# A change to a kernel

A Trainium2 kernel in raw Bass. Each change is traced through the code before it is run; then its result is given, and at the end why.

## The inputs

From the reference program:

~~~python
D_MODEL = 1024
BATCH = 1
SEQ = 1024
DEPTH = 1
N_META = 16
EPS = 1e-6
MLA_HEADS = 8
MLA_NOPE = 64
MLA_ROPE = 32
MLA_V = 64
Q_LORA = 384
KV_LORA = 256
ROPE_BASE = 10000.0
Q_BLOCK = 128
MLA_WIDTH = MLA_HEADS * MLA_V
HG_HEADS = 4
HG_DK = 128
HG_DV = 128
HG_CHUNK = 64
HG_FWIDTH = HG_HEADS * HG_DK
HG_WIDTH = HG_HEADS * HG_DV
N_GROUPS = 8
EXPERTS_PER_GROUP = 8
N_EXPERTS = N_GROUPS * EXPERTS_PER_GROUP
TOP_K = 2
D_EXPERT = 256
MOE_BLOCK = 128
IN_SIZES = (Q_LORA, KV_LORA, MLA_ROPE, HG_FWIDTH, HG_FWIDTH, HG_WIDTH, HG_WIDTH, D_MODEL, D_MODEL)
D_IN = sum(IN_SIZES)
kernel_name = 'hybrid_mla_hgrn2_hiermoe_block'
_drawn_inputs = setup_inputs
def setup_inputs(seed: int = 0) -> dict:
    key = jax.random.key(seed)
    ks = jax.random.split(key, 24)
    f32 = jnp.float32
    def nrm(k, shape, scale):
        return jax.random.normal(k, shape, f32) * scale
    def gain(k, shape):
        return 1.0 + 0.02 * jax.random.normal(k, shape, f32)
    return {
        'x': nrm(ks[0], (BATCH, SEQ, D_MODEL), 1.0),
        'meta_tokens': nrm(ks[1], (N_META, D_MODEL), 1.0),
        'attn_norm': gain(ks[2], (DEPTH, D_MODEL)),
        'w_in': nrm(ks[3], (DEPTH, D_MODEL, D_IN), D_MODEL ** -0.5),
        'q_norm': gain(ks[4], (DEPTH, Q_LORA)),
        'w_uq': nrm(ks[5], (DEPTH, Q_LORA, MLA_HEADS * (MLA_NOPE + MLA_ROPE)), Q_LORA ** -0.5),
        'kv_norm': gain(ks[6], (DEPTH, KV_LORA)),
        'w_ukv': nrm(ks[7], (DEPTH, KV_LORA, MLA_HEADS * (MLA_NOPE + MLA_V)), KV_LORA ** -0.5),
        'lb_table': nrm(ks[8], (DEPTH + 1, HG_FWIDTH), 0.5),
        'hg_norm': gain(ks[9], (DEPTH, HG_WIDTH)),
        'w_br_mla': nrm(ks[10], (DEPTH, MLA_WIDTH, D_MODEL), MLA_WIDTH ** -0.5),
        'w_br_hgrn': nrm(ks[11], (DEPTH, HG_WIDTH, D_MODEL), HG_WIDTH ** -0.5),
        'b_gate': nrm(ks[12], (DEPTH, 2, D_MODEL), 0.02),
        'w_out': nrm(ks[13], (DEPTH, D_MODEL, D_MODEL), D_MODEL ** -0.5),
        'ffn_norm': gain(ks[14], (DEPTH, D_MODEL)),
        'w_group': nrm(ks[15], (DEPTH, D_MODEL, N_GROUPS), D_MODEL ** -0.5),
        'b_group': nrm(ks[16], (DEPTH, N_GROUPS), 0.01),
        'w_route': nrm(ks[17], (DEPTH, D_MODEL, N_EXPERTS), D_MODEL ** -0.5),
        'b_route': nrm(ks[18], (DEPTH, N_EXPERTS), 0.01),
        'w1': nrm(ks[19], (DEPTH, N_EXPERTS, D_MODEL, D_EXPERT), D_MODEL ** -0.5),
        'w3': nrm(ks[20], (DEPTH, N_EXPERTS, D_MODEL, D_EXPERT), D_MODEL ** -0.5),
        'w2': nrm(ks[21], (DEPTH, N_EXPERTS, D_EXPERT, D_MODEL), D_EXPERT ** -0.5),
        'final_norm': gain(ks[22], (D_MODEL,)),
    }
def setup_inputs(seed=0):
    import zlib
    import numpy as np
    out = dict(_drawn_inputs(seed))
    spreads = {}
    factors = {'attn_norm': 3.287,
     'q_norm': 8.0,
     'kv_norm': 8.0,
     'hg_norm': 15.547,
     'b_gate': 6.649,
     'b_group': 36.88,
     'b_route': 39.944,
     'final_norm': 7.975,
     'ffn_norm': 8.0,
     'w_group': 2.729,
     'w_route': 2.915,
     'w1': 2.715}
    for name, (base, spread) in spreads.items():
        noise = np.random.default_rng([zlib.crc32(name.encode()), seed]).standard_normal(out[name].shape)
        drawn = base * np.exp(spread * noise) if base else spread * noise
        out[name] = __import__('jax').numpy.asarray(drawn.astype(out[name].dtype))
    for name, factor in factors.items():
        out[name] = (out[name] * factor).astype(out[name].dtype)
    return out
~~~

## The kernel

This version passes the check below. Parts that the changes do not touch are left out, as marked.

~~~python
from contextlib import ExitStack
import numpy as np
import concourse.bass as bass
from concourse import mybir
F32 = mybir.dt.float32
F32R = mybir.dt.float32r
I32 = mybir.dt.int32
U32 = mybir.dt.uint32
ACT = mybir.ActivationFunctionType
ALU = mybir.AluOpType
AX = mybir.AxisListType
P = 128
D = 1024
DK = D // P
SEQ = 1024
TT = SEQ // P
META = 16
NT = SEQ + META
EPS = 1e-6
QL, KVL, ROPE = 384, 256, 32
NOPE, VD, HEADS = 64, 64, 8
QH = NOPE + ROPE
HG = 4
# ... lines 24 to 27 left out
C_HQ = C_KPE + ROPE
# ... lines 29 to 35 left out
CAP = 64
NBUF = 7
XB = 3
PAIRS = EXPERTS // 2
# ... lines 40 to 46 stand in the diff
        self.eng, self.sem, self.base, self.k = eng, sem, 0, 0
    def mark(self, ins):
        ins.then_inc(self.sem, 1)
        self.k += 1
    def link(self, ins):
        self.mark(ins)
        self.eng.wait_ge(self.sem, self.base + self.k)
# ... lines 54 to 61 left out
class Ctx:
    def __init__(self, a, out):
        self.x, self.meta_tokens, self.attn_norm, self.w_in = a["x"], a["meta_tokens"], a["attn_norm"], a["w_in"]
# ... lines 65 to 78 left out
    def sem(name):
        made.append(nc.alloc_semaphore(name=name))
        return made[-1]
# ... lines 82 to 87 left out
def mm3(pe, out, lh, ll, rh, rl, start, stop):
    pe.matmul(out, lh, rh, start=start, stop=False)
    pe.matmul(out, lh, rl, start=False, stop=False)
    return pe.matmul(out, ll, rh, start=False, stop=stop)
def project_part(nc, g, sem):
    NCH = SEQ // CH
    NB = 2 * DK
    with ExitStack() as ph:
        sb = lambda n, s, d=F32: ph.enter_context(nc.sbuf_tensor(n, s, d))
        with ExitStack() as early:
            sx = lambda n, s: early.enter_context(nc.sbuf_tensor(n, s, F32))
            qs, ks, qd = sx("h_qs", [P, SEQ]), sx("h_ks", [P, SEQ]), sx("h_qd", [P, SEQ])
            gt = [sx(f"h_gt{b}", [P, SEQ]) for b in range(2)]
            S = sx("h_S", [P, 8, P])
        cqh, cql = sb("h_cqh", [P, 3, SEQ], F32R), sb("h_cql", [P, 3, SEQ], F32R)
        f, k, lf, bb, d1, q = (sb(f"h_{n}", [P, NT]) for n in ("f", "k", "lf", "b", "d1", "q"))
        with ExitStack() as early:
            sx = lambda n, s: early.enter_context(nc.sbuf_tensor(n, s, F32))
            kd, vt, ot, v = sx("h_kd", [P, NT]), sx("h_vt", [P, NT]), sx("h_ot", [P, TT, P]), sx("h_v", [P, TT + 1, P])
        ckh, ckl = sb("h_ckh", [P, 2, NT], F32R), sb("h_ckl", [P, 2, NT], F32R)
        sb("h_rest", [P, 96])
        w = [sb(f"h_w{b}", [P, DK, P]) for b in range(2)]
        wh = [sb(f"h_wh{b}", [P, DK, P], F32R) for b in range(2)]
        wl = [sb(f"h_wl{b}", [P, DK, P], F32R) for b in range(2)]
        lb_raw, lb, oml, hgain = sb("h_lb_raw", [P, 2, HG]), sb("h_lb", [P, HG]), sb("h_oml", [P, HG]), sb("h_hgain", [P, HG])
        lbd, lgain = sb("h_lbd", [P, HG]), sb("h_lgain", [P, 5])
        bias = sb("h_bias", [P, NB])
        dec = sb("h_dec", [P, NCH])
        ss, st = sb("h_ss", [P, TT]), sb("h_st", [P, 2, TT + 1])
        with ExitStack() as early:
            sx = lambda n, s: early.enter_context(nc.sbuf_tensor(n, s, F32))
            reset, sg = sx("h_reset", [P, NT]), [sx(f"h_sg{b}", [P, SEQ]) for b in range(2)]
# ... lines 120 to 122 left out
        right = lambda n, sh: g.qkv.enter_context(nc.sbuf_tensor(n, sh, F32, side="right"))
        g.QT, g.KT = right("QT", [QH, HEADS, SEQ]), right("KT", [QH, HEADS, NT])
        g.V = right("V", [P, HEADS, TT + 1, VD])
        on = vt[:, 0:SEQ]
# ... lines 127 to 133 stand in the diff
        rope_q = [bb, d1]
        x_in = [sem(f"h_x_in{n}") for n in range(TT + 1)]
        warm_ok, lbd_ok = sem("h_warm_ok"), sem("h_lbd_ok")
        gain_in, meta_in, cst_in, bias_in = sem("h_gain_in"), sem("h_meta_in"), sem("h_cst_in"), sem("h_bias_in")
        sum_ok, root_ok, u_ok, u_tr, uh_ok, ul_ok = (sem("h_sum_ok"), sem("h_root_ok"), sem("h_u_ok"), sem("h_u_tr"),
# ... lines 139 to 144 stand in the diff
            sem("h_sig_g"), sem("h_g_ok"))
        e_ok, m_ok, vtr, v_ok, ktr, kdn_ok, s0_mm, s0_ok = (
            sem("h_e_ok"), sem("h_m_ok"), sem("h_vtr"), sem("h_v_ok"), sem("h_ktr"), sem("h_kdn_ok"), sem("h_s0_mm"),
# ... lines 148 to 154 left out
        raw_ok, p_ok, ns_ok, ms_mm, nr_ok, n_ok, nh_ok, nl_ok = (
# ... lines 156 to 162 left out
        kv_src = g.w_ukv[0].rearrange("(j p) (h c) -> p j h c", p=P, h=HEADS)
        NORM_TILES, NORM_SIZE, NORM_COLS = (range(0, 3), range(3, 5)), (QL, KVL), ([(0, 512), (512, 512)], THIRDS)
        NORM_HI, NORM_LO = (cqh, ckh), (cql, ckl)
# ... lines 166 to 172 stand in the diff
        JOBS = [(kind, r) for r in range(HG) for kind in "fiqg"] + [("c", n) for n in range(3)] + [("k", n) for n in range(2)] \
            + [("p", 0)] + [("s", n) for n in range(NB)] + [("R", 0), ("V", 0), ("K", 0), ("N", 0), ("N", 1)]
        COL = {"f": C_HF, "i": C_HI, "q": C_HQ, "g": C_HG, "s": C_GM, "c": C_CQ, "k": C_CKV, "p": C_KPE}
        LAT, GATE = 4 * HG, 4 * HG + 6
# ... lines 177 to 180 left out
        at_piece = [sum(len(cols_of(m)) for m in range(J)) for J in range(len(JOBS) + 1)]
        PIECES = [(J, n) for n in range(3) for J in range(2)] + [(J, n) for J in range(2, len(JOBS)) for n in range(len(cols_of(J)))]
        spot = {piece: p for p, piece in enumerate(PIECES)}
        ended = lambda J: spot[J, len(cols_of(J)) - 1] + 1
        PER_BLOCK, LAST_BLOCK = 20, 30
        ORDER = [0, TT, 1, 2, 3, 4, 5, 6, 7]
# ... lines 187 to 189 left out
        loaded = lambda J: 16 * sum(parts.get(JOBS[m][0], 1) for m in range(J % 2, J + 1, 2))
        def used(t, J):
            kind = JOBS[J][0]
            if kind == "p":
                return t[J % 2][:, :, 0:ROPE]
# ... lines 195 to 200 stand in the diff
        g.made, g.keys_done = mm, ended(JOBS.index(("K", 0)))
        g.heads_done = ended(N_TILES[1])
        g.hi_ok, g.lo_ok, g.hk_ok, g.hv_ok, g.hn_ok, g.rope_out, g.sg_out, g.low_ok, g.low_all = (
            hi_ok, lo_ok, hk_ok, hv_ok, hn_ok, rope_out, sg_out, wl_ok, len(JOBS))
        first_half = lambda B: {11: 1, 13: 2} if B == 0 else {
            2 * (at_piece[J] - at_piece[4 * B]) + 1: J for J in (range(4 * B, 4 * B + 4) if B < HG else range(LAT, GATE))}
        def sync(sp):
            def load_x(n):
                rows, col = place(ORDER[n])
                if rows == META:
                    sp.dma_start(x[n][0:META, :], g.meta_tokens).then_inc(x_in[n], 16)
                else:
                    sp.dma_start(x[n], g.x[0, col - META:col - META + P, :]).then_inc(x_in[n], 16)
            def load_w(J):
                kind, r = JOBS[J]
                flat = w[J % 2][:, :, :].rearrange("p j n -> p (j n)")
                if kind == "p":
                    sp.dma_start(w[J % 2][:, :, 0:ROPE], w_src[:, :, C_KPE:C_KPE + ROPE]).then_inc(w_in[J % 2], 16)
# ... lines 219 to 225 left out
                else:
                    part = q_src[:, :, :, NOPE:QH] if kind == "R" else q_src[:, :, 4 * r:4 * r + 4, 0:NOPE]
                    size = HEADS * ROPE
# ... lines 229 to 243 stand in the diff
                sp.dma_start(hgain[:, :], g.hg_norm[0].rearrange("(h p) -> p h", p=P)).then_inc(cst_in, 16)
            with nc.allow_non_contiguous_dma(reason="a small bias turned once"):
                sp.dma_start(bias[:, :], g.b_gate[0].rearrange("a (j p) -> p (a j)", p=P)).then_inc(bias_in, 16)
                sp.dma_start(lgain[:, 0:3], g.q_norm[0].rearrange("(j p) -> p j", p=P)).then_inc(bias_in, 16)
                sp.dma_start(lgain[:, 3:5], g.kv_norm[0].rearrange("(j p) -> p j", p=P)).then_inc(bias_in, 16)
            for J in range(2, len(JOBS)):
                sp.wait_ge(wl_ok, J - 1)
                load_w(J)
                if J == HEAD - 2:
                    sp.wait_ge(nl_ok, 2)
                    for c in range(4):
                        sp.dma_start(cos[c * ROPE:(c + 1) * ROPE, :], g.rope_cos).then_inc(rope_in, 16)
                        sp.dma_start(sin[c * ROPE:(c + 1) * ROPE, :], g.rope_sin).then_inc(rope_in, 16)
            sp.wait_ge(kpe_ok, 1)
            for h in range(HEADS):
                sp.dma_start(g.KT[NOPE:QH, h, :], kpe[0:ROPE, :]).then_inc(rope_out, 16)
            for r in range(2):
                sp.wait_ge(rq_ok, r + 1)
                for c in range(4):
                    sp.dma_start(g.QT[NOPE:QH, 4 * r + c, :], rope_q[r][c * ROPE:(c + 1) * ROPE, 0:SEQ]).then_inc(rope_out, 16)
            sp.wait_ge(rope_out, 32 * HEADS)
        def gpsimd(pool):
            pool.memset(g.ident[:, :], 0.0).then_inc(consts, 1)
            pool.memset(g.ones[:, :], 1.0).then_inc(consts, 1)
            pool.memset(g.eps[:, :], EPS).then_inc(consts, 1)
# ... lines 269 to 276 left out
            pool.memset(reset[:, META:NT:CH], 0.0).then_inc(cst, 1)
            pool.memset(reset[:, 0:1], 0.0).then_inc(cst, 1)
            cv = causal[:, :].rearrange("p (c t) -> p c t", t=CH)
            ov = g.ones[:, :].rearrange("p (c t) -> p c t", t=CH)
# ... lines 281 to 295 left out
        def scalar(act):
            def sums(n):
                rows, _ = place(ORDER[n])
# ... lines 299 to 307 stand in the diff
                act.activation(g.uTh[:, :, col:col + rows], turned_u(n, rows), ACT.Copy).then_inc(uh_ok, 1)
            def split(J):
                if J >= 2:
                    act.wait_ge(mm, ended(J - 2))
                act.wait_ge(w_in[J % 2], loaded(J))
                act.activation(used(wh, J), used(w, J), ACT.Copy).then_inc(wh_ok, 1)
            def piece(J, n):
# ... lines 315 to 321 stand in the diff
                        act.wait_ge(b_ok, 3 * r)
                    act.activation(f[:, c:c + m], src, ACT.Sigmoid).then_inc(sig_f, 1)
                elif kind == "i":
                    if r >= 2:
                        act.wait_ge(lo_ok, 2 * (r - 1))
                    act.activation(vt[:, c:c + m], src, ACT.Copy).then_inc(vt_ok, 1)
                elif kind == "q":
                    act.activation(q[:, c:c + m], src, ACT.Sigmoid).then_inc(sig_q, 1)
                elif kind == "g":
                    act.activation(gt[r % 2][:, c:c + m], src, ACT.Sigmoid).then_inc(sig_g, 1)
                elif kind in "ck":
                    j = r if kind == "c" else 3 + r
                    if j == 1:
                        act.wait_ge(m_ok, 4 * (HG - 1) + 2)
                    act.activation(raw[j][:, c:c + m], src, ACT.Copy).then_inc(raw_ok, 1)
                elif kind == "p":
                    if n == 0:
                        act.wait_ge(m_ok, 4 * HG)
                    act.activation(kpe[0:ROPE, c:c + m], bank(p % 3, 0, m, ROPE), ACT.Copy).then_inc(pp_ok, 1)
                elif kind == "s":
                    if r >= 2:
                        act.wait_ge(sg_out[r % 2], 16 * (r // 2))
                    act.activation(sg[r % 2][:, c:c + m], src, ACT.Sigmoid, bias=bias[:, r:r + 1]).then_inc(sg_ok, 1)
                elif kind == "V":
                    rows = P if n < TT else META
                    if n == 0:
                        act.wait_ge(sg_out[0], 16 * (NB // 2))
                        act.wait_ge(sg_out[1], 16 * (NB // 2))
                    act.activation(g.V[0:rows, :, n, :], bank(p % 3, 0, 512, rows).rearrange("p (h c) -> p h c", h=HEADS),
                                   ACT.Copy).then_inc(hv_ok, 1)
                elif kind in "KN":
                    head = 2 * (n // 3) if kind == "K" else 4 * r + 2 * (n // 2)
                    for b in range(2):
                        src = g.ps[NOPE * b:NOPE * (b + 1), (p % 3) * 512:(p % 3) * 512 + m]
                        if kind == "K":
                            act.activation(g.KT[0:NOPE, head + b, c:c + m], src, ACT.Copy).then_inc(hk_ok, 1)
                        else:
                            act.activation(g.QT[0:NOPE, head + b, c:c + m], src, ACT.Copy, scale=SCALE).then_inc(hn_ok, 1)
            def root(z):
                for n, (c, m) in enumerate(NORM_COLS[z]):
                    act.wait_ge(ms_mm, 2 * z + n + 1)
                    act.activation(rt[:, c:c + m], bank(3 + n, 0, m), ACT.Sqrt, scale=1.0 / NORM_SIZE[z],
                                   bias=g.eps[:, :]).then_inc(nr_ok, 1)
# ... lines 365 to 378 left out
            def decays(r):
                act.wait_ge(b_ok, 3 * r + 3)
                act.activation(kd[:, :], lf[:, :], ACT.Exp).then_inc(e_ok, 1)
                act.activation(ks[:, :], d1[:, 0:SEQ], ACT.Exp, scale=-1.0).then_inc(e_ok, 1)
                act.activation(qs[:, :], d1[:, 0:SEQ], ACT.Exp).then_inc(e_ok, 1)
                act.activation(qd[:, :], bb[:, META:NT], ACT.Exp).then_inc(e_ok, 1)
                act.activation(dec[:, :], bb[:, META + CH - 1:NT:CH], ACT.Exp).then_inc(e_ok, 1)
            def values(r):
                for y in range(2):
                    act.wait_ge(vtr, 3 * r + y + 1)
                    act.activation(v[:, 4 * y:4 * y + 4, :], bank((RB, ZB)[y]).rearrange("p (t c) -> p t c", t=4),
                                   ACT.Copy).then_inc(v_ok, 1)
# ... lines 391 to 406 stand in the diff
            for B in range(HG + 1):
                r = B - 1
                splits = first_half(B)
                for s in range(PER_BLOCK if B < HG else LAST_BLOCK):
                    if s == 0 and r >= 0:
# ... lines 412 to 415 left out
                        act.activation(S[:, 0, :], bank(ZB, 0, P), ACT.Copy).then_inc(s0_ok, 1)
                        piece(4 * r + 3, 1)
                    if s % 2 == 0 and s > 0:
# ... lines 419 to 425 stand in the diff
                        high_o(r - 1, s // 2 - 1)
                    if s in splits and splits[s] % 4 != 3 or s in splits and B == HG:
                        split(splits[s] + 1)
# ... lines 429 to 431 left out
                    if s == 16:
                        if r >= 0:
                            act.wait_ge(sq_ok, TT * r + TT)
                            act.activation(ss[:, :], ss[:, :], ACT.Sqrt, scale=1.0 / P, bias=g.eps[:, :]).then_inc(rt_ok, 1)
                        if B < HG:
                            split(4 * B + 4)
# ... lines 438 to 441 left out
            piece(*piece_at(HG, LAST_BLOCK // 2 - 1))
            for n in range(NB):
                split(GATE + n + 1)
                piece(GATE + n, 0)
                if n in (2, 6):
                    root(n // 4)
                piece(GATE + n, 1)
                if n in (4, 8):
                    high_n(n // 4 - 1)
            for J in range(HEAD, len(JOBS)):
                if J + 1 < len(JOBS):
                    split(J + 1)
                if JOBS[J][0] != "R":
                    for n in range(len(cols_of(J))):
                        piece(J, n)
# ... lines 457 to 459 left out
                            g.first_expos(act)
        def vector(dve):
# ... lines 462 to 469 stand in the diff
                dve.scalar_tensor_tensor(out=u[n % 2][0:rows, :], in0=x[n][0:rows, :], scalar=st[0:rows, 1, n:n + 1],
                                         in1=gain[0:rows, :], op0=ALU.mult, op1=ALU.mult).then_inc(u_ok, 1)
            def low_u(n):
                rows, col = place(ORDER[n])
                dve.wait_ge(uh_ok, n + 1)
                dve.tensor_tensor(g.uTl[:, :, col:col + rows], turned_u(n, rows), g.uTh[:, :, col:col + rows].bitcast(F32),
                                  ALU.subtract).then_inc(ul_ok, 1)
            def low(J):
                dve.wait_ge(wh_ok, J + 1)
                low_part = wh[J % 2][:, :, ROPE:2 * ROPE] if JOBS[J][0] == "p" else used(wl, J)
                dve.tensor_tensor(low_part, used(w, J), used(wh, J).bitcast(F32), ALU.subtract).then_inc(wl_ok, 1)
            def forget(r):
                dve.wait_ge(sig_f, 3 * r + 3)
                c.link(dve.tensor_scalar(f[:, :], f[:, :], oml[:, r:r + 1], lb[:, r:r + 1], ALU.mult, ALU.add))
                dve.tensor_scalar(k[:, :], f[:, :], -1.0, 1.0, ALU.mult, ALU.add).then_inc(f_ok, 1)
            def cumulate(r):
                dve.wait_ge(lf_ok, r + 1)
                dve.tensor_tensor_scan(bb[:, :], reset[:, :], lf[:, :], 0.0, ALU.mult, ALU.add).then_inc(b_ok, 1)
            def differences(r):
                dve.wait_ge(b_ok, 3 * r + 1)
                bv, dv1, dv2 = chunked(bb), chunked(d1, 0), chunked(lf)
                c.mark(dve.tensor_tensor(dv1, bv, bv[:, :, CH // 2 - 1:CH // 2].to_broadcast([P, NCH, CH]), ALU.subtract))
                dve.tensor_tensor(dv2, bv[:, :, CH - 1:CH].to_broadcast([P, NCH, CH]), bv, ALU.subtract).then_inc(b_ok, 1)
                dve.tensor_tensor(lf[:, 0:META], bb[:, META - 1:META].to_broadcast([P, META]), bb[:, 0:META],
# ... lines 494 to 503 left out
            def decayed(r):
# ... lines 505 to 507 left out
                dve.tensor_tensor(ks[:, :], ks[:, :], k[:, META:NT], ALU.mult).then_inc(m_ok, 1)
# ... lines 509 to 516 left out
            def states(r, t):
# ... lines 518 to 520 left out
                for ci in range(4):
# ... lines 522 to 527 left out
                    dve.scalar_tensor_tensor(out=S[:, (n + 1) % 8, :], in0=S[:, n % 8, :], scalar=dec[:, n:n + 1],
                                             in1=bank(KVB(ci), 0, P), op0=ALU.mult, op1=ALU.add).then_inc(s_ok, 1)
# ... lines 530 to 548 left out
            def squares_n(z):
# ... lines 550 to 552 left out
                for j in NORM_TILES[z]:
                    dve.wait_ge(raw_ok, sum(len(cols_of(LAT + m)) for m in range(j + 1)))
# ... lines 555 to 557 left out
                    else:
                        c.link(dve.tensor_tensor(sq_part[:, 0:width], one, one, ALU.mult))
                        ins = dve.tensor_tensor(sq[:, 0:width], sq[:, 0:width], sq_part[:, 0:width], ALU.add)
# ... lines 561 to 564 left out
            def normed_n(z):
# ... lines 566 to 568 left out
                for j in NORM_TILES[z]:
                    one = raw[j][:, 0:width]
                    ins = dve.scalar_tensor_tensor(out=one, in0=one, scalar=lgain[:, j:j + 1], in1=rt[:, 0:width],
# ... lines 572 to 574 left out
            def low_n(z):
                width = NORM_HI[z].shape[2]
                dve.wait_ge(ns_ok, 2)
                for j in NORM_TILES[z]:
                    dve.wait_ge(nh_ok, j + 1)
                    hi, lo = (t[z][:, j - NORM_TILES[z][0], :] for t in (NORM_HI, NORM_LO))
                    ins = dve.tensor_tensor(lo, raw[j][:, 0:width], hi.bitcast(F32), ALU.subtract)
                    if j == NORM_TILES[z][-1]:
                        ins.then_inc(nl_ok, 1)
            def rotated_q(n):
# ... lines 585 to 588 left out
                src = bank(p % 3)
                at_pos = slice(META + cols.start, META + cols.stop)
                dve.wait_ge(mm, p + 1)
                c.mark(dve.stream_shuffle(out=turned_q[:, cols], in_=src, mask=SWAP))
                c.link(dve.scalar_tensor_tensor(out=rope_q[r][:, cols], in0=src, scalar=SCALE, in1=cos[:, at_pos], op0=ALU.mult,
                                                op1=ALU.mult))
                dve.sem_inc(hr_ok, 1)
                c.link(dve.scalar_tensor_tensor(out=turned_q[:, cols], in0=turned_q[:, cols], scalar=SCALE, in1=sin[:, at_pos],
                                                op0=ALU.mult, op1=ALU.mult))
                ins = dve.tensor_tensor(rope_q[r][:, cols], rope_q[r][:, cols], turned_q[:, cols], ALU.add)
# ... lines 599 to 602 left out
            def summed_p(n):
                c0, m = cols_of(LAT + 5)[n]
                at_bank = spot[LAT + 5, n] % 3 * 512
                dve.wait_ge(pp_ok, n + 1)
                dve.tensor_tensor(kpe[0:ROPE, c0:c0 + m], kpe[0:ROPE, c0:c0 + m],
                                  g.ps[ROPE:2 * ROPE, at_bank:at_bank + m], ALU.add).then_inc(p_ok, 1)
            def rotated_k():
                dve.wait_ge(p_ok, 3)
                dve.wait_ge(rq_ok, 2)
                rows = slice(0, ROPE)
                c.link(dve.stream_shuffle(out=turned_q[rows, :], in_=kpe[rows, :], mask=SWAP))
# ... lines 614 to 629 stand in the diff
            dve.wait_ge(lb_ok, 1)
            c.link(dve.tensor_scalar(oml[:, :], lb[:, :], -1.0, 1.0, ALU.mult, ALU.add))
            for B in range(HG + 1):
                r = B - 1
                splits = first_half(B)
                for s in range(PER_BLOCK if B < HG else LAST_BLOCK):
# ... lines 636 to 651 left out
                    if s in splits and splits[s] % 4 != 3 or s in splits and B == HG:
                        low(splits[s] + 1)
# ... lines 654 to 679 left out
            for n in range(NB):
                low(GATE + n + 1)
# ... lines 682 to 687 left out
            for J in range(HEAD, len(JOBS)):
                if J + 1 < len(JOBS):
                    low(J + 1)
                if J == HEAD:
                    for n in range(4):
                        rotated_q(n)
                    rotated_k()
        def tensor(pe):
# ... lines 696 to 708 stand in the diff
                    pe.wait_ge(sig_f, 3 * r + n)
                elif kind == "i":
                    pe.wait_ge(vt_ok, 3 * r + n)
                elif kind == "q":
                    pe.wait_ge(q_ok, 2 * r + n)
# ... lines 714 to 720 stand in the diff
                    pe.wait_ge(sg_ok, 2 * r + n)
                elif kind == "R":
                    pe.wait_ge(hr_ok, n)
# ... lines 724 to 729 left out
            def half(J, n, y):
# ... lines 731 to 735 left out
                col, m = cols_of(J)[n]
                if cols_of(J) is REAL:
                    col += META
# ... lines 739 to 748 stand in the diff
            def head_piece(J, n):
                kind, r = JOBS[J]
                p = at_piece[J] + n
                c, m = cols_of(J)[n]
                cleared(p)
                hi, lo = (t[J % 2][:, :, :].rearrange("p j n -> p (j n)") for t in (wh, wl))
                if kind == "V":
                    rows = P if n < TT else META
                    for j in range(2):
                        last = mm3(pe, bank(p % 3, 0, 512, rows), ckh[:, j, n * P:n * P + rows], ckl[:, j, n * P:n * P + rows],
                                   hi[:, j * 512:(j + 1) * 512], lo[:, j * 512:(j + 1) * 512], j == 0, j == 1)
                elif kind == "K":
                    for j in range(2):
                        cols = slice(j * 512 + n // 3 * P, j * 512 + n // 3 * P + P)
                        last = mm3(pe, bank(p % 3, 0, m), hi[:, cols], lo[:, cols], ckh[:, j, c:c + m], ckl[:, j, c:c + m],
                                   j == 0, j == 1)
                else:
                    for j in range(3):
                        cols = slice(j * 256 + n // 2 * P, j * 256 + n // 2 * P + P)
                        last = mm3(pe, bank(p % 3, 0, m), hi[:, cols], lo[:, cols], cqh[:, j, c:c + m], cql[:, j, c:c + m],
                                   j == 0, j == 2)
                last.then_inc(mm, 1)
            def sums_n(z):
                pe.wait_ge(ns_ok, z + 1)
                for n, (c, m) in enumerate(NORM_COLS[z]):
                    if z:
                        pe.wait_ge(nr_ok, 2)
                    pe.matmul(bank(3 + n, 0, m), g.ones[:, :], sq[:, c:c + m], start=True, stop=True).then_inc(ms_mm, 1)
# ... lines 777 to 802 left out
            def result(r, t):
# ... lines 804 to 807 left out
                for ci in range(4):
                    n = 4 * t + ci
                    pe.matmul(g.ps[ci * CH:(ci + 1) * CH, OB * 512:OB * 512 + P], qd[:, n * CH:(n + 1) * CH], S[:, n % 8, :],
# ... lines 811 to 816 stand in the diff
                    for t in range(4):
                        tt = 4 * y + t
                        last = pe.transpose(bank((RB, ZB)[y], t * P, P), vt[:, META + tt * P:META + (tt + 1) * P], g.ident[:, :])
                    last.then_inc(vtr, 1)
                pe.transpose(bank(AB, 0, P, META), vt[:, 0:META], g.ident[:, :]).then_inc(vtr, 1)
            def turn_results(r, y):
# ... lines 823 to 827 left out
                for t in range(4):
                    last = pe.transpose(bank(RB, t * P, P), ot[:, 4 * y + t, :], g.ident[:, :])
                last.then_inc(otr, 1)
            def slot(B, s):
# ... lines 832 to 852 left out
                if B < HG:
                    if s == 16:
                        turn_values(B)
# ... lines 856 to 865 stand in the diff
                    J, n = piece_at(B, s // 2)
# ... lines 867 to 874 stand in the diff
                for y in range(2):
                    half(GATE + n, y, 0)
                    half(GATE + n, y, 1)
# ... lines 878 to 885 left out
def attention_part(nc, g, sem):
    with ExitStack() as ph:
        sb = lambda n, s, d=F32: ph.enter_context(nc.sbuf_tensor(n, s, d))
# ... lines 889 to 893 left out
        rest_p, rest_T = sb("t_rest_p", [P, NT]), sb("t_rest_T", [P, TT + 1, P])
        mask_r, warm = sb("t_mask_r", [P, META]), sb("t_warm", [P, 1])
        negmax, total, inv = sb("t_negmax", [P, 3]), sb("t_total", [P, 3]), sb("t_inv", [P, 3])
        zeroed, mask_in, rest_ok, warm_ok = sem("t_zeroed"), sem("t_mask_in"), sem("t_rest_ok"), sem("t_warm_ok")
# ... lines 898 to 910 left out
        FILL = list(range(2, DK)) + [0, 1]
        rows = lambda i: P - META if i == 0 else P
# ... lines 913 to 936 left out
        def sync(sp):
            def load_w(f):
                src = br[1][:, :, FILL[f] * P:(FILL[f] + 1) * P] if f < DK else br[0][:, :, (f - DK) * P:(f - DK + 1) * P]
                sp.dma_start(g.br_w[f % 2][:, :, :], src).then_inc(w_in[f % 2], 16)
            def load_gate(f):
                sp.dma_start(g.br_gate[f % 2][:, 1, :], g.gates[D + FILL[f] * P:D + (FILL[f] + 1) * P, :]).then_inc(gate_in[f % 2], 16)
# ... lines 943 to 985 left out
        def expo(act, k, b):
            n, i = steps[k]
            act.wait_ge(mx_ok[b], k + 1)
            act.activation(pr[b][0:rows(i), 0:P * (i + 1)], score(k, b, 0, P * (i + 1)), ACT.Exp,
                           bias=negmax[0:rows(i), b:b + 1], accum_out=total[0:rows(i), b:b + 1]).then_inc(exp_ok[b], 1)
# ... lines 991 to 1070 left out
        def vector(dve):
# ... lines 1072 to 1085 left out
            def low(k):
                n, i = steps[k]
                c0, m = out_cols(i)
                dve.wait_ge(oh_ok, k // 2 + 1)
                dve.tensor_tensor(g.omTl[:, n, c0:c0 + m], g.ps[:, O_BANK * 512:O_BANK * 512 + m],
                                  g.omTh[:, n, c0:c0 + m].bitcast(F32), ALU.subtract).then_inc(ol_ok, 1)
            def split(f):
                dve.wait_ge(wh_ok, f + 1)
                dve.tensor_tensor(g.br_wl[f % 2][:, :, :], g.br_w[f % 2][:, :, :], g.br_wh[f % 2][:, :, :].bitcast(F32),
                                  ALU.subtract).then_inc(wl_ok, 1)
# ... lines 1096 to 1152 left out
        def tensor(pe):
# ... lines 1154 to 1181 left out
            def fill(h):
# ... lines 1183 to 1188 left out
                for j in (2 * y, 2 * y + 1):
                    last = mm3(pe, fill_bank, g.br_wh[f % 2][:, j, :], g.br_wl[f % 2][:, j, :], g.ohTh[:, j, cols],
# ... lines 1191 to 1246 left out
def phase_branches(nc, g):
    left = lambda st, n, sh, d=F32: st.enter_context(nc.sbuf_tensor(n, sh, d))
    with ExitStack() as ph:
        sem = semaphores(nc, ph)
# ... lines 1251 to 1260 left out
        def _(sp):
# ... lines 1262 to 1264 left out
        def _(pool):
# ... lines 1266 to 1268 left out
        def _(act):
# ... lines 1270 to 1272 left out
        def _(dve):
# ... lines 1274 to 1276 left out
        def _(pe):
# ... lines 1278 to 1290 left out
def merge_part(nc, g, sem):
    w, wh, wl, wo, M = g.br_w, g.br_wh, g.br_wl, g.wo_raw, g.M
# ... lines 1293 to 1298 left out
    bank = lambda i: g.ps[:, i * 512:(i + 1) * 512]
# ... lines 1300 to 1305 left out
    ORDER = [(n, q) for n in range(DK - 2) for q in range(2)] + [(n, q) for q in range(2) for n in (DK - 2, DK - 1)]
# ... lines 1307 to 1345 left out
    def tensor(pe):
        for n, q in ORDER:
# ... lines 1348 to 1352 left out
            for j in range(4):
                last = mm3(pe, bank(2 * (n % 4) + q), wh[n % 2][:, j, :], wl[n % 2][:, j, :], g.omTh[:, j, cols],
# ... lines 1355 to 1374 left out
def output_part(nc, g, sem):
    with ExitStack() as here:
        mh, ml, x = g.mh, g.ml, g.h_tile
        merged = lambda t: g.M[t // 4][:, :, t % 4 * P:t % 4 * P + P]
        sb = lambda n, s, d=F32: here.enter_context(nc.sbuf_tensor(n, s, d))
        gain, hT = g.norm_gain, g.hT
# ... lines 1381 to 1383 left out
        st = sb("f_stat", [P, 4])
# ... lines 1385 to 1406 left out
        rk_mm, P_ok, oh_mm, cum_ok, slot_ok, rows_ok, warm_ok, dv, rec_out = (
# ... lines 1408 to 1412 left out
        bank = lambda i, a=0, n=512: g.ps[:, i * 512 + a:i * 512 + a + n]
        LG = lambda t: bank(6 if t < TT - 1 else 0, 0, R)
        RK, LISTS = bank(6, P, EXPERTS), lambda a, n: bank(7, a, n)
        def sync(sp):
            def load_x(t):
                sp.dma_start(x[t % 2][:, :], g.x[0, t * P:(t + 1) * P, :]).then_inc(x_in[t % 2], 16)
# ... lines 1419 to 1513 left out
        def scalar(act):
            def split(t):
                if t == 0:
                    act.wait_ge(g.wol_ok, DK // 2)
                act.wait_ge(g.m_ok, 14 if t < 4 else 16)
                if t >= 2:
                    act.wait_ge(w_mm, 2 * (t - 2) + 2)
                act.activation(mh[t % 2][:, :, :], merged(t), ACT.Copy).then_inc(mh_ok, 1)
            def square(t, q):
# ... lines 1523 to 1581 left out
        def vector(dve):
            c = Steps(dve, dv)
            def low(t):
                dve.wait_ge(mh_ok, t + 1)
                dve.tensor_tensor(ml[t % 2][:, :, :], merged(t), mh[t % 2][:, :, :].bitcast(F32), ALU.subtract).then_inc(ml_ok, 1)
            def add(t, q):
# ... lines 1588 to 1597 left out
            def scaled(t):
                dve.wait_ge(rt_ok, t + 1)
                c.link(dve.reciprocal(sc[:, 14:15], st[:, 3:4]))
                if t:
                    dve.wait_ge(u_out, 16 * t)
                dve.scalar_tensor_tensor(out=u[:, :], in0=x[t % 2][:, :], scalar=sc[:, 14:15], in1=gain[:, :],
                                         op0=ALU.mult, op1=ALU.mult).then_inc(u_ok, 1)
# ... lines 1605 to 1613 left out
            def choose(t):
                M = V[t % 2]
# ... lines 1616 to 1648 left out
            def place(t):
                M = V[t % 2]
                dve.wait_ge(rk_mm, t + 1)
                for k in range(2):
                    ins = dve.scalar_tensor_tensor(out=tmp[:, :], in0=M[:, k, 2, :], scalar=1.0, in1=RK, op0=ALU.mult,
# ... lines 1654 to 1721 left out
        def tensor(pe):
            def quarter(t, n):
# ... lines 1724 to 1730 left out
                for j in range(4 * (n % 2), 4 * (n % 2) + 4):
                    last = mm3(pe, bank(2 * b + q), mh[b][:, j, :], ml[b][:, j, :], g.woh[:, q, j, :], g.wol[:, q, j, :],
# ... lines 1733 to 1735 left out
            def turn(t, q):
# ... lines 1737 to 1739 left out
                for j in range(4):
                    last = pe.transpose(bank(4 + q, j * P, P), x[t % 2][:, (4 * q + j) * P:(4 * q + j + 1) * P], g.ident[:, :])
                last.then_inc(h_tr, 1)
            def logits(t, q):
# ... lines 1744 to 1752 left out
                for j in range(4 * q, 4 * q + 4):
                    last = pe.matmul(LG(t), hT[:, j, :], wr[:, j, :], start=j == 0, stop=j == DK - 1)
# ... lines 1755 to 1770 left out
            def keep_up(n):
                for _ in range(n):
                    pe.matmul(bank(1, 0, P), g.ident[:, :], g.ones[:, :], start=True, stop=True)
# ... lines 1774 to 1801 left out
def experts_part(nc, g, sem):
    HALF = DE // 2
    LATE = (SLOTS // CAP - 1) * EXPERTS
    with ExitStack() as here:
        sb = lambda n, s, d=F32: here.enter_context(nc.sbuf_tensor(n, s, d))
# ... lines 1807 to 1828 left out
        st = sb("z_stat", [P, 2, TT])
        wide = lambda b: g.r13[b][:, :, :, :].rearrange("p r j f -> p (r j f)")
        h = [wide(1 + t // 4)[:, t % 4 * D:t % 4 * D + D] for t in range(TT)]
        gain, square = g.r2[1][:, 0, :], g.r2[1][:, 1, :]
        pair = [wide(3 + t // 2)[:, t % 2 * 2 * D:t % 2 * 2 * D + 2 * D].rearrange("p (c d) -> p c d", c=2) for t in range(TT)]
        gain_in, stored = sem("z_gain_in"), sem("z_stored")
# ... lines 1835 to 1840 left out
        first_ok, sum_ok, ss_ok, rt_ok, rc_ok, o_ok = (sem("z_first_ok"), sem("z_sum_ok"), sem("z_ss_ok"), sem("z_rt_ok"),
                                                       sem("z_rc_ok"), sem("z_o_ok"))
        y_src = g.y.rearrange("(t c) d -> t c d", c=2)
        bank = lambda i, a=0, n=512, r0=0, r1=P: g.ps[r0:r1, i * 512 + a:i * 512 + a + n]
# ... lines 1845 to 1963 left out
        def scalar(act):
# ... lines 1965 to 1976 left out
            def results(e):
# ... lines 1978 to 1983 left out
                for q in range(2):
                    act.activation(y[i % XB][CAP * k:CAP * (k + 1), q * 512:(q + 1) * 512],
                                   bank(Y_BANK + e % 2, 0, 512, CAP * q, CAP * (q + 1)), ACT.Copy,
                                   scale=g.gate[CAP * q:CAP * (q + 1), e:e + 1]).then_inc(y_ok, 1)
# ... lines 1988 to 1998 left out
            def late(k, e, c):
# ... lines 2000 to 2006 left out
                for q in range(2):
                    act.wait_ge(v_dn_mm, 2 * k + q + 1)
                    act.activation(late_y[:, q * 512:(q + 1) * 512], late_bank(Y_BANK + q, rows=CAP), ACT.Copy,
                                   scale=rec[:, 1:2]).then_inc(v_y_ok, 1)
# ... lines 2011 to 2016 left out
        def vector(dve):
# ... lines 2018 to 2041 left out
            def scaled(t):
                dve.wait_ge(rt_ok, t + 1)
                dve.reciprocal(st[:, 1, t:t + 1], st[:, 1, t:t + 1]).then_inc(rc_ok, 1)
                dve.wait_ge(rc_ok, t + 1)
                dve.scalar_tensor_tensor(out=pair[t][:, 0, :], in0=h[t], scalar=st[:, 1, t:t + 1], in1=gain,
                                         op0=ALU.mult, op1=ALU.mult).then_inc(o_ok, 1)
# ... lines 2048 to 2154 left out
def phase_experts(nc, g):
    with ExitStack() as ph:
        sem = semaphores(nc, ph)
# ... lines 2158 to 2161 left out
        def _(sp):
# ... lines 2163 to 2166 left out
        def _(pool):
# ... lines 2168 to 2170 left out
        def _(act):
# ... lines 2172 to 2175 left out
        def _(dve):
# ... lines 2177 to 2179 left out
        def _(pe):
# ... lines 2181 to 2183 left out
def program(nc, a, out):
# ... lines 2185 to 2190 left out
    with ExitStack() as keep:
        g.most = keep.enter_context(nc.sbuf_tensor("most", [P, 1], I32))
        g.ident = keep.enter_context(nc.sbuf_tensor("ident", [P, P], F32))
        g.ones = keep.enter_context(nc.sbuf_tensor("ones", [P, P], F32))
        g.eps = keep.enter_context(nc.sbuf_tensor("eps", [P, 1], F32))
# ... lines 2196 to 2199 left out
        g.ps = keep.enter_context(nc.psum_tensor("ps", [P, 8 * 512], F32))
# ... lines 2201 to 2206 left out
        g.uTh = g.uT.enter_context(nc.sbuf_tensor("uTh", [P, DK, NT], F32R, side="right"))
# ... lines 2208 to 2214 left out
        right = lambda n, sh, d=F32: late.enter_context(nc.sbuf_tensor(n, sh, d, side="right"))
# ... lines 2216 to 2234 left out
        g.src, g.dst, g.gate = right("src", [P, PAIRS], I32), right("dst", [P, PAIRS], I32), right("gate", [P, EXPERTS])
# ... lines 2236 to 2271 left out
~~~

## The check

Each version is built for the chip and then run in the instruction-level simulator with its race detector on. The run must end, and the outputs must be finite and agree with the reference within bounds. A version can fail by a data race, a semaphore race, a deadlock, NaN or inf, wrong values, a read of memory that it has not written, or a refusal by the build. The simulator fills memory that was never written with NaN and refuses most reads of bytes that still belong to an earlier tile. The race detector takes semaphore waits and drains, with what follows from them, as order. Queue order serves between TensorE's matmuls and transposes, except in the row-tile case below; on another engine it does not order a compute instruction's write after an earlier compute instruction's read, whatever the distance. It also counts as data races, when nothing orders them, two engines on one PSUM bank and 32-partition quadrant, reads included; two matmuls from different row tiles of one tiling mode into one bank and quadrant; and two Pool instructions in which different Q7 cores both read or both write the same 16 partitions, the cores being counted from each operand's start partition. A wait on an engine's compute instruction covers its earlier compute instructions. Most reads of SBUF or PSUM bytes last written under another tensor's name are refused, padding included.

## Change 1, to the kernel above

~~~diff
--- before.py
+++ after.py
@@ -40,7 +40,7 @@
 AHEAD = 3
 LEAST = -3.0e38
 SKIP = 4096.0
-THIRDS = [(0, 352), (352, 352), (704, NT - 704)]
+THIRDS = [(0, META + 256), (META + 256, 384), (META + 640, 384)]
 SWAP = [(i + ROPE // 2) % ROPE for i in range(ROPE)]
 class Steps:
     def __init__(self, eng, sem):
@@ -127,7 +127,7 @@
         flat = lambda one: one[:, :, :].rearrange("p a b -> p (a b)")
         x = [one[:, 0:SEQ] for one in (qs, ks, qd, kd, k, lf, bb)] + [flat(ot), flat(S)]
         u = [q[:, 0:SEQ], gt[1][:, :]]
-        square, gain = d1[:, 0:SEQ], gt[0][:, :]
+        square, gain, gain_row = d1[:, 0:SEQ], gt[0][:, :], vt[0:1, 0:SEQ]
         raw = [f, k, lf, bb, d1]
         sq, sq_part, rt = reset, vt, reset
         cos, sin, turned_q, kpe = f, k, lf, q
@@ -139,6 +139,7 @@
                                                      sem("h_uh_ok"), sem("h_ul_ok"))
         consts, cst, lb_ok, dv = sem("h_consts"), sem("h_cst"), sem("h_lb_ok"), sem("h_dv")
         w_in = [sem(f"h_w_in{b}") for b in range(2)]
+        gain_mm = sem("h_gain_mm")
         wh_ok, wl_ok, mm = sem("h_wh_ok"), sem("h_wl_ok"), sem("h_mm")
         sig_f, f_ok, lf_ok, b_ok, vt_ok, sig_q, q_ok, sig_g, g_ok = (
             sem("h_sig_f"), sem("h_f_ok"), sem("h_lf_ok"), sem("h_b_ok"), sem("h_vt_ok"), sem("h_sig_q"), sem("h_q_ok"),
@@ -166,7 +167,7 @@
         bank = lambda i, a=0, n=512, rows=P: g.ps[0:rows, i * 512 + a:i * 512 + a + n]
         chunked = lambda t, c=META: t[:, c:c + SEQ].rearrange("p (c t) -> p c t", t=CH)
         REAL, FULL = [(0, 512), (512, 512)], THIRDS
-        turned_u = lambda n, rows: g.ps[:, (4 + 2 * (n % 2)) * 512:(6 + 2 * (n % 2)) * 512].rearrange(
+        turned_u = lambda n, rows: g.ps[:, (2 if n == 2 else 4 + 2 * (n % 2)) * 512:][:, 0:D].rearrange(
             "p (j t) -> p j t", j=DK)[:, :, 0:rows]
         RB, TB, AB, OB, ZB = 3, 4, 5, 6, 7
         KVB = lambda c: 4 + c
@@ -195,6 +196,8 @@
             if kind in "RN":
                 return t[J % 2][:, 0:6, :]
             return t[J % 2][:, :, :]
+        def spot_bank(p):
+            return {3: 1, 4: 3}.get(p, 1 if p == 5 else p % 3)
         def piece_at(B, p):
             return PIECES[at_piece[4 * B] + p]
         N_TILES = [J for J, (kind, _) in enumerate(JOBS) if kind == "N"]
@@ -229,15 +232,14 @@
                     for j in range(3):
                         sp.dma_start(flat[:, j * size:(j + 1) * size].rearrange("p (h c) -> p h c", h=part.shape[2]),
                                      part[:, j, :, :]).then_inc(w_in[J % 2], 16)
+            sp.dma_start(gain_row, g.attn_norm[0:1, :]).then_inc(gain_in, 16)
             load_x(0)
-            sp.dma_start(gain, g.attn_norm[0:1, :].to_broadcast([P, D])).then_inc(gain_in, 16)
             load_x(1)
             load_x(2)
             load_w(0)
             load_x(3)
-            load_x(4)
             load_w(1)
-            for n in range(5, TT + 1):
+            for n in range(4, TT + 1):
                 load_x(n)
             with nc.allow_non_contiguous_dma(reason="small vectors turned once"):
                 sp.dma_start(lb_raw[:, :, :], g.lb_table.rearrange("a (h p) -> p a h", p=P)).then_inc(cst_in, 16)
@@ -299,9 +301,6 @@
                 act.wait_ge(x_in[n], 16)
                 act.activation(square[0:rows, :], x[n][0:rows, :], ACT.Square,
                                accum_out=st[0:rows, 0, n:n + 1]).then_inc(sum_ok, 1)
-                act.wait_ge(sum_ok, n + 1)
-                act.activation(st[0:rows, 1, n:n + 1], st[0:rows, 0, n:n + 1], ACT.Sqrt, scale=1.0 / D,
-                               bias=g.eps[0:rows, :]).then_inc(root_ok, 1)
             def high_u(n):
                 rows, col = place(ORDER[n])
                 act.wait_ge(u_tr, n + 1)
@@ -315,7 +314,7 @@
                 kind, r = JOBS[J]
                 c, m = cols_of(J)[n]
                 p = spot[J, n]
-                src = bank(p % 3, 0, m)
+                src = bank(spot_bank(p), 0, m)
                 act.wait_ge(mm, p + 1)
                 if kind == "f":
                     if r:
@@ -391,16 +390,22 @@
                 act.wait_ge(vtr, 3 * r + 3)
                 act.activation(v[0:META, TT, :], bank(AB, 0, P, META), ACT.Copy).then_inc(v_ok, 1)
             act.wait_ge(consts, 3)
-            act.activation(dec[:, 0:1], g.eps[:, :], ACT.Sqrt).then_inc(warm_ok, 1)
+            act.activation(dec[:, 0:1], g.eps[:, :], ACT.Sigmoid).then_inc(warm_ok, 1)
             sums(0)
             sums(1)
+            sums(2)
             high_u(0)
-            for n in range(1, TT + 1):
+            split(0)
+            high_u(1)
+            high_u(2)
+            sums(3)
+            split(1)
+            for n in range(3, TT + 1):
                 if n + 1 <= TT:
                     sums(n + 1)
                 high_u(n)
-                if n in (1, 4):
-                    split(n // 4)
+                if n in (6, 8):
+                    piece(1, n // 2 - 3)
             act.wait_ge(lbd_ok, 1)
             act.activation(lb[:, :], lbd[:, :], ACT.Sigmoid).then_inc(lb_ok, 1)
             act.wait_ge(bias_in, 48)
@@ -419,7 +424,8 @@
                         t = s // 2 - 1
                         if r >= 0 and t + 1 < TT:
                             kd_rows(r, t + 1)
-                        piece(*piece_at(B, t))
+                        if piece_at(B, t) not in ((1, 0), (1, 1)):
+                            piece(*piece_at(B, t))
                         if r >= 0 and t < TT:
                             result(r, t)
                     if r >= 1 and s in (2, 4):
@@ -462,8 +468,8 @@
             c = Steps(dve, dv)
             def scaled(n):
                 rows, _ = place(ORDER[n])
-                dve.wait_ge(root_ok, n + 1)
-                c.link(dve.reciprocal(st[0:rows, 1, n:n + 1], st[0:rows, 1, n:n + 1]))
+                dve.wait_ge(sum_ok, n + 1)
+                c.link(dve.tensor_scalar(st[0:rows, 1, n:n + 1], st[0:rows, 0, n:n + 1], D * EPS, -0.5, ALU.add, ALU.mult))
                 dve.wait_ge(x_in[n], 16)
                 if n >= 2:
                     dve.wait_ge(u_tr, n - 1)
@@ -614,16 +620,21 @@
                 c.mark(dve.tensor_tensor(kpe[rows, :], kpe[rows, :], cos[rows, :], ALU.mult))
                 c.link(dve.tensor_tensor(turned_q[rows, :], turned_q[rows, :], sin[rows, :], ALU.mult))
                 dve.tensor_tensor(kpe[rows, :], kpe[rows, :], turned_q[rows, :], ALU.add).then_inc(kpe_ok, 1)
-            dve.wait_ge(gain_in, 16)
+            dve.wait_ge(gain_mm, 1)
+            c.link(dve.tensor_scalar(gain, g.ps[:, 0:D], float(D) ** 0.5, None, ALU.mult))
             scaled(0)
             scaled(1)
+            scaled(2)
             low_u(0)
-            for n in range(1, TT + 1):
+            low(0)
+            low_u(1)
+            low_u(2)
+            scaled(3)
+            low(1)
+            for n in range(3, TT + 1):
                 if n + 1 <= TT:
                     scaled(n + 1)
                 low_u(n)
-                if n in (1, 4):
-                    low(n // 4)
             dve.wait_ge(cst_in, 32)
             dve.tensor_tensor(lbd[:, :], lb_raw[:, 0, :], lb_raw[:, 1, :], ALU.subtract).then_inc(lbd_ok, 1)
             dve.wait_ge(cst, 6)
@@ -696,13 +707,16 @@
             def flip(n):
                 rows, _ = place(ORDER[n])
                 pe.wait_ge(u_ok, n + 1)
-                if n >= 2:
+                if n >= 3:
                     pe.wait_ge(ul_ok, n - 1)
                 for j in range(DK):
                     last = pe.transpose(turned_u(n, rows)[:, j, :], u[n % 2][0:rows, j::DK], g.ident[0:rows, 0:rows])
                 last.then_inc(u_tr, 1)
             def cleared(p):
-                J, n = PIECES[p - 3]
+                before = {3: 1, 4: None, 5: 3, 6: 0, 7: 5, 8: 2}.get(p, p - 3)
+                if before is None:
+                    return
+                J, n = PIECES[before]
                 kind, r = JOBS[J]
                 n += 1
                 if kind == "f":
@@ -714,7 +728,7 @@
                 elif kind == "g":
                     pe.wait_ge(g_ok, 2 * r + n)
                 elif kind in "ck":
-                    pe.wait_ge(raw_ok, p - 2 - at_piece[LAT])
+                    pe.wait_ge(raw_ok, before + 1 - at_piece[LAT])
                 elif kind == "p":
                     pe.wait_ge(p_ok, n)
                 elif kind == "s":
@@ -739,10 +753,10 @@
                 if JOBS[J][0] == "p":
                     for j in range(4 * y, 4 * y + 4):
                         for u_one in (g.uTh, g.uTl):
-                            last = pe.matmul(bank(p % 3, 0, m, 2 * ROPE), wh[J % 2][:, j, 0:2 * ROPE], u_one[:, j, col:col + m],
+                            last = pe.matmul(bank(spot_bank(p), 0, m, 2 * ROPE), wh[J % 2][:, j, 0:2 * ROPE], u_one[:, j, col:col + m],
                                              start=j == 0 and u_one is g.uTh, stop=j == DK - 1 and u_one is g.uTl)
                 for j in range(4 * y, 4 * y + 4) if JOBS[J][0] != "p" else ():
-                    last = mm3(pe, bank(p % 3, 0, m), wh[J % 2][:, j, :], wl[J % 2][:, j, :], g.uTh[:, j, col:col + m],
+                    last = mm3(pe, bank(spot_bank(p), 0, m), wh[J % 2][:, j, :], wl[J % 2][:, j, :], g.uTh[:, j, col:col + m],
                                g.uTl[:, j, col:col + m], j == 0, j == DK - 1)
                 if y == 1:
                     last.then_inc(mm, 1)
@@ -811,6 +825,8 @@
                               start=False, stop=True).then_inc(o_mm, 1)
             def turn_values(r):
                 pe.wait_ge(vt_ok, 3 * r + 3)
+                if r == 0:
+                    pe.wait_ge(sig_f, 3)
                 if r >= 2:
                     pe.wait_ge(on_ok, 2 * (r - 2) + 2)
                 for y in range(2):
@@ -856,10 +872,23 @@
                     if s == PER_BLOCK - 1:
                         pe.wait_ge(m_ok, 4 * B + 1)
                         pe.transpose(bank(TB, 0, P, META), kd[:, 0:META], g.ident[:, :]).then_inc(ktr, 1)
+            def keep_up(n, b):
+                for _ in range(n):
+                    pe.matmul(bank(b, 0, P), g.ones[:, :], g.ones[:, :], start=True, stop=True)
             pe.wait_ge(consts, 4)
-            for n in range(4):
-                flip(n)
-            NEEDS = (4, 7, 9)
+            keep_up(6, 2)
+            pe.wait_ge(gain_in, 16)
+            for q in range(2):
+                last = pe.matmul(bank(q), g.ones[0:1, :], gain_row[:, q * 512:(q + 1) * 512], start=True, stop=True)
+            last.then_inc(gain_mm, 1)
+            keep_up(10, 2)
+            flip(0)
+            keep_up(8, 0)
+            flip(1)
+            keep_up(4, 0)
+            flip(2)
+            keep_up(12, 0)
+            NEEDS = (3, 6, 9)
             for B in range(HG + 1):
                 for s in range(PER_BLOCK if B < HG else LAST_BLOCK):
                     slot(B, s)
@@ -867,8 +896,8 @@
                     if B == 0 and s < 12 and s % 2 == 0:
                         pe.wait_ge(ul_ok, NEEDS[n])
                     half(J, n, s % 2)
-                    if B == 0 and s + 4 <= TT:
-                        flip(s + 4)
+                    if B == 0 and s + 3 <= TT:
+                        flip(s + 3)
             for n in range(NB):
                 if n in (2, 6):
                     sums_n(n // 4)
~~~

### Trace

1. The diff in order.
- `THIRDS` becomes (0,272), (272,384), (656,384), used by FULL pieces, NORM_COLS[1] and `summed_p`.
- `gain_row` = `vt[0:1, 0:SEQ]`, and semaphore `gain_mm` is added.
- `turned_u` puts tile 2 in banks 2,3; the other tiles stay in 4,5 or 6,7.
- `spot_bank`: p=3→1, 4→3, 5→1, otherwise p%3.
- `sync`: one-row gain DMA first, and `load_w(1)` before x[4].
- `sums` loses its wait on `sum_ok` and its Sqrt. The scalar prologue is reordered, with `piece(1,0)` and `piece(1,1)` run early and skipped later.
- `scaled`: `tensor_scalar` with D*EPS, -0.5, `ALU.add, ALU.mult` replaces the reciprocal.
- Vector prologue: gain comes from banks 0,1 times sqrt(D); low/low_u are reordered.
- `flip`, `cleared`, `half`, `turn_values`, `keep_up`, `NEEDS` and the `flip(s + 3)` loop change on TensorE.

2. THIRDS. 272+384+384 = 1040 = NT, and each width is at most 512. ORDER is 0, TT, 1, 2, ...: tiles 0..2 fill columns 0..271, tiles 3..5 fill 272..655, tiles 6..8 fill 656..1039. `NEEDS = (3, 6, 9)` matches.

3. Gain path. SP writes `vt[0:1]` and increments `gain_in` to 16. PE has `pe.wait_ge(gain_in, 16)`, then two K=1, N=512 fp32 matmuls into banks 0 and 1, `ones[0:1,:]` being stationary, written before `consts` 4. The second increments `gain_mm`, and the wait on it covers the first. Could `keep_up(8, 0)` write bank 0 while VectorE reads it? It stands after `flip(0)`, whose `pe.wait_ge(u_ok, 1)` follows the linked gain write on VectorE. `keep_up(10, 2)` touches bank 2 only. Closed. Gain lands in `gt[0]`, which is neither a u buffer (q, gt[1]) nor an x buffer.

4. Is `vt` overwritten too early by `piece(1, 0)`? It waits `mm` at 2, incremented by PE after the gain matmuls. That covers them, and they followed the DMA. No x or u buffer aliases `vt`. Closed.

5. Flips and PSUM. flip(0): banks 4,5. flip(1): 6,7. flip(2): 2,3, with only PE writes earlier in bank 2. flip(3): 6,7, waiting `ul_ok` 2, so low_u(1) is done. flip(4): 4,5, `ul_ok` 3. flip(5): 6,7, `ul_ok` 4, so low_u(3) is done. flip(8): `ul_ok` 7. Each ScalarE read precedes VectorE's read through `uh_ok`. The u slots: scaled(2) waits `u_tr` 1, scaled(3) waits `u_tr` 2. Closed.

6. Piece banks. PIECES are p0=(0,0), p1=(1,0), p2=(0,1), p3=(1,1), p4=(0,2), p5=(1,2), p6=(2,0). Banks are 0,1,2,1,3,1,0,1,2. `cleared`: 3→1, 5→3, 6→0, 7→5, 8→2, then p-3; each names the last user of its bank. p2 and p4 enter banks 2,3 after `ul_ok` 6 and 9, so tile 2 is gone. p4's reader must finish before `turn_values(0)` writes RB=3: the added `pe.wait_ge(sig_f, 3)` does that. The wrapper around `cleared` for p<3 is in left-out lines. For kinds c and k, `before + 1` equals the old `p - 2` when before = p-3.

7. Deadlock? PE s=0 needs `ul_ok` 3. VectorE runs scaled 0..2, low_u(0), low(0), low_u(1), low_u(2). low(0) waits `wh_ok` 1, and `split(0)` follows only high_u(0). low_u(2) needs high_u(2) and flip(2), which has no `ul_ok` wait. scaled(3) needs `sum_ok` 4: `sums(3)` follows high_u(2). low(1) needs split(1), whose DMA has no wait. Flips 3..8 follow s=0..5; s=4 needs `ul_ok` 6, for which flip(5) came at s=2. At n=6 ScalarE runs high_u(6) (flip at s=3), then piece(1,0), needing `mm` 2, also reached at s=3. At n=8, piece(1,1) needs `mm` 4, reached at s=7. Its p3 needs `vt_ok` 1, already given at n=6. p5 needs `vt_ok` 2. No cycle. The `vt_ok` counts stay 1, 2, 3 for pieces (1,0), (1,1), (1,2), and the skip avoids a second increment.

8. Removed waits. `sum_ok` is now awaited by VectorE, and covers the accumulator column `st[:,0,n]`. `root_ok` has no printed waiter or incrementer left. On ScalarE, sums(0), sums(1) and sums(2) now write `square` (`d1`) back to back, where the removed `act.wait_ge(sum_ok, n + 1)` stood between them. Nobody reads `square`; it is a write after a write in one FIFO queue. The check excludes a write after an earlier read from queue order, and does not name this case. The Trainium skill (PSUM page) calls ScalarE's queue strict FIFO. The race remains possible, not shown.

9. The arithmetic of `scaled`. The old scalar was 1/sqrt(ss/D + EPS). With gain multiplied by sqrt(D) = 32, the new scalar must be (ss + D*EPS) to the power -0.5, about 1/32 for ss near 1024. The code has `ALU.add, ALU.mult` with -0.5: (1024 + 0.001) * -0.5, about -512. Then u = x * -512 * 32 * attn_norm, about -16384 times the right value. Could something later undo it? The sign is flipped, and the scale enters the sigmoids of f, q, g and the gates, which are not normalised. The factor also depends on each token's ss. The q and kv norms cancel magnitude, not sign, and `kpe` has no norm after it. So the branch outputs change grossly, and with them routing and output.

10. Finite? Sigmoids saturate to 0 or 1. f stays between lb and 1, so its log is finite; with CH=32 (four chunks per 128-token tile) the half-chunk exponent is at most about 16 times |ln lb|, some tens. Squares of values near 1e5 are about 1e10. The softmax takes `bias=negmax`. Nothing printed overflows.

11. Other operands. The VectorE gain read takes one PSUM input over two banks and writes SBUF. `dec` warmed with Sigmoid is rewritten later. `g.ps[:, 3072:][:, 0:D]` is exactly 1024 wide. The space does not grow.

12. Weighing. Step 9 holds on every schedule: the inverse root is replaced by a product with -0.5. The only rival is the write-after-write on `square`, which would be met first if counted, but no rule given counts it. Bank, semaphore and slot orders close. The forecast is a run that ends with finite, wrong outputs.

Verdict before the run: it gives wrong values (chance of passing: 3 in 100).

### Result

The version failed with a data race.

~~~text
RaceCondition: Single-core race (core 0)
WRITE(h_d1) without proper synchronization with prior op WRITE(h_d1) which is Activation instruction #2, but this WRITE is only synchronized with Activation instructions through #0.
Prior Instruction I-331 : ACT Activation wait:S[h_x_in0]>=16 out=[dt.float32@h_d1_set:[[1040, 128], [1, 1024]], dt.float32@h_st_set:[[18, 128], [1, 1]]] in=[dt.float32@h_qs_set:[[1024, 128], [1, 1024]], 0, 1, 0] func=ActivationFunctionType.Square  update:S[h_sum_ok]++1
Current Instruction I-333 : ACT Activation wait:S[h_x_in1]>=16 out=[dt.float32@h_d1_set:[[1040, 16], [1, 1024]], dt.float32@h_st_set+1:[[18, 16], [1, 1]]] in=[dt.float32@h_ks_set:[[1024, 16], [1, 1024]], 0, 1, 0] func=ActivationFunctionType.Square  update:S[h_sum_ok]++1
~~~

## Trying a fix

Step 8 found this pair but did not count it: I-331 and I-333 are `sums(0)` and `sums(1)`, both writing `h_d1`, ordered only through #0. A self-wait on `sum_ok` must precede each later Square. Step 9's product also needs mending: power -0.5, not multiplication.

~~~diff
--- before.py
+++ after.py
@@ -299,4 +299,6 @@
             def sums(n):
                 rows, _ = place(ORDER[n])
+                if n:
+                    act.wait_ge(sum_ok, n)
                 act.wait_ge(x_in[n], 16)
                 act.activation(square[0:rows, :], x[n][0:rows, :], ACT.Square,
@@ -470,5 +472,5 @@
                 rows, _ = place(ORDER[n])
                 dve.wait_ge(sum_ok, n + 1)
-                c.link(dve.tensor_scalar(st[0:rows, 1, n:n + 1], st[0:rows, 0, n:n + 1], D * EPS, -0.5, ALU.add, ALU.mult))
+                c.link(dve.tensor_scalar(st[0:rows, 1, n:n + 1], st[0:rows, 0, n:n + 1], D * EPS, -0.5, ALU.add, ALU.pow))
                 dve.wait_ge(x_in[n], 16)
                 if n >= 2:
~~~

Before Square n, `sum_ok` at n means all earlier Squares have finished, so their writes to `h_d1` are ordered; these increments precede the wait in the same queue, so no cycle arises and no count changes. With `ALU.pow`, (ss + D*EPS) to -0.5 times 32 equals the old inverse root. What could still fail is a build that lacks that operation, or a race in the reordered prologue or a left-out line that the first stop hid; the traced bank and semaphore orders close. Chance of passing: 84 in 100.

The patched version was refused by the build.

~~~text
DOES NOT COMPILE: (TensorScalarPtr: I-1418)Source Kernel "kernel:"File "kernel.py",line 474 [INTERNAL_ERROR] [NCC_IXCG864] ISA check failed
 6# 0x0000564A6856A59B in bin/walrus_driver
[cut]
~~~

### A second try, on top of the first

The first fault is not reported again, but the patch fell short: the build refuses it, so nothing shows yet whether the race is gone. Line 474 is, by the diff's numbering plus the two inserted lines, the `tensor_scalar` in `scaled`. Its immediates and two-operation form stand elsewhere, as in `forget`; the new element is `ALU.pow`, so that operation in this form is the likely reason for `ISA check failed`. The message is cut after its stack. Restoring `ALU.mult` would bring back step 9's wrong values. A repair must supply the inverse root by means the kernel already builds: the removed Sqrt on ScalarE with `root_ok`, then `dve.reciprocal`. Since that Sqrt divides by D, the gain's factor sqrt(D) must become 1.0. The Sqrt's own wait on `sum_ok` also orders successive Squares, replacing the inserted wait.

~~~diff
--- before.py
+++ after.py
@@ -299,9 +299,10 @@
             def sums(n):
                 rows, _ = place(ORDER[n])
-                if n:
-                    act.wait_ge(sum_ok, n)
                 act.wait_ge(x_in[n], 16)
                 act.activation(square[0:rows, :], x[n][0:rows, :], ACT.Square,
                                accum_out=st[0:rows, 0, n:n + 1]).then_inc(sum_ok, 1)
+                act.wait_ge(sum_ok, n + 1)
+                act.activation(st[0:rows, 1, n:n + 1], st[0:rows, 0, n:n + 1], ACT.Sqrt, scale=1.0 / D,
+                               bias=g.eps[0:rows, :]).then_inc(root_ok, 1)
             def high_u(n):
                 rows, col = place(ORDER[n])
@@ -471,6 +472,6 @@
             def scaled(n):
                 rows, _ = place(ORDER[n])
-                dve.wait_ge(sum_ok, n + 1)
-                c.link(dve.tensor_scalar(st[0:rows, 1, n:n + 1], st[0:rows, 0, n:n + 1], D * EPS, -0.5, ALU.add, ALU.pow))
+                dve.wait_ge(root_ok, n + 1)
+                c.link(dve.reciprocal(st[0:rows, 1, n:n + 1], st[0:rows, 1, n:n + 1]))
                 dve.wait_ge(x_in[n], 16)
                 if n >= 2:
@@ -624,5 +625,5 @@
                 dve.tensor_tensor(kpe[rows, :], kpe[rows, :], turned_q[rows, :], ALU.add).then_inc(kpe_ok, 1)
             dve.wait_ge(gain_mm, 1)
-            c.link(dve.tensor_scalar(gain, g.ps[:, 0:D], float(D) ** 0.5, None, ALU.mult))
+            c.link(dve.tensor_scalar(gain, g.ps[:, 0:D], 1.0, None, ALU.mult))
             scaled(0)
             scaled(1)
~~~

Each Sqrt waits for its own Square, so the next Square follows a completed write to `h_d1`. `root_ok` rises once per tile and VectorE awaits n + 1, so no cycle appears; the scalar is again 1/sqrt(ss/D + EPS), with an unscaled gain. The gain broadcast, new banks and new order of tiles stay. A race in the reordered prologue, or in left-out lines, is the main risk, because the first stop came at instruction #2. Chance of passing: 83 in 100.

The patched version passed the check.

The run confirms, in the simulator and not on a chip, that the patch cures the race. It gives up one part of the change, ScalarE without the Sqrt; the multiplication by 1.0 now only copies the gain. No run showed the wrong values of step 9, so they stay unproven. The refused line 474 differs from the line that had been built before only in `ALU.pow`, which bears out the reason given for the refusal. "The first stop came at instruction #2" is false: #2 is the prior write; the stop came at I-333. The second try's "new order of tiles" is wrong as well: `ORDER` is unchanged, and it is the order of the prologue's steps that is new.

## Why change 1 failed

The deciding rule comes from the check: semaphore waits and drains count as order, and queue order serves TensorE. ScalarE's queue therefore does not order two writes of `square`. Before the change, `act.wait_ge(sum_ok, n + 1)` did, though it stood there for the Sqrt.

The chip would likely not be harmed by this pair: no printed line reads the squares from `square`. Strict FIFO on the PSUM page does not settle completion order.

The trace in hindsight. Step 8 went wrong. It found the exact pair and then set it aside because the check's wording names only "a write after an earlier read". It left the race "possible, not shown" and did not count it in the forecast. The check also says that the detector "takes semaphore waits and drains, with what follows from them, as order" and grants queue order to TensorE instructions. With no wait between the Squares of `sums(0)` and `sums(1)` except on a DMA, that was enough to expect a race at the second Square. Step 12 then ranked it below the arithmetic.

Step 9's arithmetic holds on the printed operations. Its wrong output was never run, since the race stopped the version first. The patched version does not have that fault, because it restores the Sqrt and the reciprocal and sets the gain's factor to 1.0.

To carry over. When an edit removes a wait on an engine other than TensorE, list every buffer that the neighbouring instructions write, scratch outputs nobody reads included, and find another wait or drain that orders each rewrite.
